# A change to a kernel

A Trainium2 kernel in raw Bass. Each change is traced through the code before it is run; then its result is given, and at the end why.

## The inputs

From the reference program:

~~~python
D_MODEL = 1024
BATCH = 1
SEQ = 256
DEPTH = 1
POOL_WIDTH = D_MODEL // 2
POOL_WINDOWS = (2, 4, 8, 16)
N_POOL_GROUPS = 4
POOL_GROUP = POOL_WIDTH // N_POOL_GROUPS
HEAD_DIM = 64
N_Q_HEADS = (D_MODEL // 2) // HEAD_DIM
N_KV_HEADS = N_Q_HEADS // 4
Q_PER_KV = N_Q_HEADS // N_KV_HEADS
ATTN_WIDTH = N_Q_HEADS * HEAD_DIM
KV_WIDTH = N_KV_HEADS * HEAD_DIM
WINDOW = 128
BLOCK = 128
N_BUCKETS = 32
MAX_DISTANCE = 128
N_EXPERTS = 32
TOP_K = 4
D_FF = D_MODEL
SWIGLU_LIMIT = 7.0
SWIGLU_ALPHA = 1.702
RMS_EPS = 1e-5
IN_WIDTH = POOL_WIDTH + ATTN_WIDTH + 2 * KV_WIDTH + 2 * D_MODEL
SPLITS = (POOL_WIDTH,
          POOL_WIDTH + ATTN_WIDTH,
          POOL_WIDTH + ATTN_WIDTH + KV_WIDTH,
          POOL_WIDTH + ATTN_WIDTH + 2 * KV_WIDTH,
          POOL_WIDTH + ATTN_WIDTH + 2 * KV_WIDTH + D_MODEL)
kernel_name = "hybrid_pool_swa_sink_moe"
_drawn_inputs = setup_inputs
def setup_inputs(seed: int = 0) -> dict:
    key = jax.random.key(seed)
    ks = jax.random.split(key, 20)
    f32 = jnp.float32
    n = lambda k, shape, s: jax.random.normal(k, shape, f32) * s
    return {
        "x": n(ks[0], (BATCH, SEQ, D_MODEL), 1.0),
        "norm1_g": 1.0 + n(ks[1], (DEPTH, D_MODEL), 0.02),
        "w_in": n(ks[2], (DEPTH, D_MODEL, IN_WIDTH), D_MODEL ** -0.5),
        "pool_w": n(ks[3], (DEPTH, N_POOL_GROUPS, POOL_GROUP, POOL_GROUP), POOL_GROUP ** -0.5),
        "pool_scale": 1.0 + n(ks[4], (DEPTH, POOL_WIDTH), 0.02),
        "w_pool_proj": n(ks[5], (DEPTH, POOL_WIDTH, D_MODEL), POOL_WIDTH ** -0.5),
        "sinks": n(ks[6], (DEPTH, N_Q_HEADS), 1.0),
        "w_attn_proj": n(ks[7], (DEPTH, ATTN_WIDTH, D_MODEL), ATTN_WIDTH ** -0.5),
        "w_out": n(ks[8], (DEPTH, D_MODEL, D_MODEL), D_MODEL ** -0.5),
        "norm2_g": 1.0 + n(ks[9], (DEPTH, D_MODEL), 0.02),
        "w_router": n(ks[10], (DEPTH, D_MODEL, N_EXPERTS), D_MODEL ** -0.5),
        "b_router": n(ks[11], (DEPTH, N_EXPERTS), 0.01),
        "w_up": n(ks[12], (DEPTH, N_EXPERTS, D_MODEL, 2 * D_FF), D_MODEL ** -0.5),
        "b_up": n(ks[13], (DEPTH, N_EXPERTS, 2 * D_FF), 0.01),
        "w_down": n(ks[14], (DEPTH, N_EXPERTS, D_FF, D_MODEL), D_FF ** -0.5),
        "b_down": n(ks[15], (DEPTH, N_EXPERTS, D_MODEL), 0.01),
        "rel_bias": n(ks[16], (N_BUCKETS, N_Q_HEADS), 0.5),
        "final_g": 1.0 + n(ks[17], (D_MODEL,), 0.02),
    }
def setup_inputs(seed=0):
    import zlib
    import numpy as np
    out = dict(_drawn_inputs(seed))
    spreads = {}
    factors = {'sinks': 2.829, 'b_up': 8.0, 'b_down': 8.0, 'final_g': 2.871}
    for name, (base, spread) in spreads.items():
        noise = np.random.default_rng([zlib.crc32(name.encode()), seed]).standard_normal(out[name].shape)
        drawn = base * np.exp(spread * noise) if base else spread * noise
        out[name] = __import__('jax').numpy.asarray(drawn.astype(out[name].dtype))
    for name, factor in factors.items():
        out[name] = (out[name] * factor).astype(out[name].dtype)
    return out
~~~

## The kernel

This version passes the check below. Parts that the changes do not touch are left out, as marked.

~~~python
import math
from contextlib import ExitStack
import numpy as np
import concourse.bass as bass
from concourse import mybir
F32 = mybir.dt.float32
I32 = mybir.dt.int32
ALU = mybir.AluOpType
ACT = mybir.ActivationFunctionType
AX = mybir.AxisListType
P = 128
D = 1024
SEQ = 256
TT = SEQ // P
KD = D // P
# ... lines 16 to 19 left out
HEADS, KV_HEADS, HD = 8, 2, 64
ATTN_WIDTH = HEADS * HD
KW = ATTN_WIDTH // P
WINDOW = 128
N_BUCKETS, MAX_DISTANCE = 32, 128
MASKED = -1e30
E, TOP_K = 32, 4
LIMIT, ALPHA, EPS = 7.0, 1.702, 1e-5
SLOTS = P // 2
PASSES = E // 2
ROUNDS = SEQ // SLOTS - 1
LISTED = 16
NJ, CH = 4, 512
CF = CH // 2
UNRANKED = 1024.0
R = 10
SLOT = KD * CH
LANDED = 16
BIAS_PASS = 2
C_U, C_KV, C_Q, C_GP, W_POOL, C_GPA, W_ATTN, C_GA, C_GA2, W_OUT0, W_OUT1 = range(11)
MIXER_LOADS = 11
W_IN_LOAD = [C_U, C_Q, C_KV, C_GP, C_GPA, C_GA, C_GA2]
GATE_POOL_AT = POOL_WIDTH + ATTN_WIDTH + 2 * KV_HEADS * HD
GATE_ATTN_AT = GATE_POOL_AT + D
KK, MH = 4, 2
UP_LOADS = 2 * KK
LOADS = UP_LOADS + 2 * MH
EXPERTS_AT = MIXER_LOADS + 1
# ... lines 48 to 54 stand in the diff
    return 4 * (kk // 2) + 2 * e + kk % 2 if in_pairs(g) else 2 * kk + e
def down_place(g, m, e):
    return UP_LOADS + (2 * e + m if in_pairs(g) else 2 * m + e)
def down_row(g, i):
    return i % 2 if in_pairs(g) else (i - UP_LOADS) // 2
def up_row(g, i):
    return 2 * (i // 4) + i % 2 if in_pairs(g) else i // 2
def count_landed():
    loads = [len(range(slot, MIXER_LOADS, R)) for slot in range(R)]
# ... lines 64 to 70 stand in the diff
                at[g, i] = at[g, i - 1]
            else:
                loads[slot] += 1
                at[g, i] = slot, loads[slot]
    return at, loads
LANDED_AT, LANDED_LOADS = count_landed()
UNITS = ([(f"xT{m}", "act") for m in range(4)]
         + [("rstd_rows", "hT"), ("bias_rows", "dve")]
         + [("u0", "dve"), ("u1", "dve"), ("kv", "dve"), ("q0", "act"), ("q1", "act")]
         + [("pool0", "act"), ("pool1", "act")]
         + [(f"scores1_{i}", "dve") for i in range(4)] + [(f"scores0_{i}", "dve") for i in range(2)]
         + [(f"gate_pool{c}", "dve") for c in range(KD - 1)]
# ... lines 83 to 103 left out
def hybrid_block_kernel(nc, x, norm1_g, w_in, pool_w, pool_scale, w_pool_proj, sinks, w_attn_proj,
# ... lines 105 to 109 left out
    skew = nc.dram_tensor("skew", [HEADS, 3 * WINDOW], F32, kind="Internal").ap()
    with ExitStack() as ctx:
        def sb(name, shape, dt=F32):
            return ctx.enter_context(nc.sbuf_tensor(name, shape, dt))
        def sem(name):
            return ctx.enter_context(nc.semaphore(name))
        ring = sb("ring", [P, R, SLOT])
        bank = [ctx.enter_context(nc.psum_tensor(f"bank{i}", [P, CH], F32)) for i in range(8)]
# ... lines 118 to 122 left out
        hidT = h_buf[:, D:2 * D].rearrange("p (k s) -> p k s", k=KD)
# ... lines 124 to 140 left out
        xgT = z_buf[:, :].rearrange("p (k s) -> p k s", k=KD)
# ... lines 142 to 155 left out
        ones, before = row_buf[:, 0:P], row_buf[:, P:2 * P]
# ... lines 157 to 204 left out
        full = [sem(f"slot{i}_full") for i in range(R)]
        x_loaded = [sem("x0_loaded"), sem("x1_loaded")]
        g2_loaded, g1_turned, g1_ready, w_u_begun = sem("g2_loaded"), sem("g1_turned"), sem("g1_ready"), sem("w_u_begun")
        rows2_freed, rows3_freed, second_landed = sem("rows2_freed"), sem("rows3_freed"), [sem("second0_landed"), sem("second1_landed")]
        begun, begun_copied, logits_done = sem("begun"), sem("begun_copied"), sem("logits_done")
        parts_done, parts_copied = sem("parts_done"), sem("parts_copied")
        third_landed = [sem("third0_landed"), sem("third1_landed")]
# ... lines 212 to 233 left out
        up_done, cols_done = sem("up_done"), sem("cols_done")
        glu_ready, lin_ready = sem("glu_ready"), sem("lin_ready")
        sigmoid_ready, gated_ready = sem("sigmoid_ready"), sem("gated_ready")
        hid_ready = sem("hid_ready")
        hidT_done, hidT_copied = sem("hidT_done"), sem("hidT_copied")
        down_done = sem("down_done")
# ... lines 240 to 246 stand in the diff
        bias_done, bias_added = sem("bias_done"), sem("bias_added")
        y0_copied, y1_copied = sem("y0_copied"), sem("y1_copied")
        ids_ready = sem("ids_ready")
        pick_ready, spread_ready, rows_ready = sem("pick_ready"), sem("spread_ready"), sem("rows_ready")
        gather_done, xg_copied = sem("gather_done"), sem("xg_copied")
        spreadT_done, spreadT_copied = sem("spreadT_done"), sem("spreadT_copied")
        scatter_done = sem("scatter_done")
        added = sem("added")
# ... lines 255 to 265 left out
        def load_at(n):
            return full[n % R], LANDED * (n // R + 1)
        up_banks, down_banks, turn_bank, gather_bank = bank[0:4], bank[4:6], bank[6], bank[7]
        def scatter_bank(q, last):
            return bank[(6, 7, 4, 5)[q] if last else (6, 4, 5, 7)[q]]
        def gate_bufs(j, last):
            at = m_buf if j % 2 and last else swi
# ... lines 273 to 280 stand in the diff
            def load_w_in(n, c):
                wide = min(CH, w_in_d.shape[1] - c * CH)
                sp.dma_start(ring[:, n % R, 0:KD * wide].rearrange("p (k n) -> p k n", k=KD),
                             w_in_d[:, c * CH:c * CH + wide].rearrange("(k p) n -> p k n", p=P)).then_inc(full[n % R], LANDED)
            def load_rows(n, src):
                sp.dma_start(ring[:, n % R, :].rearrange("p (k n) -> p k n", n=D),
                             src.rearrange("(k p) n -> p k n", p=P)).then_inc(full[n % R], LANDED)
            def load_expert(slot, load, pair):
                dst = ring[:, slot, :]
                if load < UP_LOADS:
                    kk, e = load // 2, load % 2
                    src = w_up_d[bass.ds(pair * 2 + e, 1)].rearrange("e (p k) n -> p (e k n)", p=P)
                    sp.dma_start(dst, src[:, kk * SLOT:(kk + 1) * SLOT]).then_inc(full[slot], LANDED)
                else:
                    m, e = (load - UP_LOADS) // 2, load % 2
# ... lines 296 to 302 stand in the diff
                else:
                    src = w_down_d[2 * g + e:2 * g + e + 1].rearrange("e (p k) n -> p (e k n)", p=P)
                sp.dma_start(ring[:, slot:slot + 2, :].rearrange("p s n -> p (s n)"), src).then_inc(full[slot], LANDED)
            def load_half(slot, g, load, h, landed):
                part = slice(h * SLOT // 2, (h + 1) * SLOT // 2)
                e = load % 2
                if load < UP_LOADS:
                    src = w_up_d[2 * g + e:2 * g + e + 1].rearrange("e (p k) n -> p (e k n)", p=P)
                    src = src[:, (load // 2) * SLOT:(load // 2 + 1) * SLOT]
                else:
                    m = (load - UP_LOADS) // 2
                    src = w_down_d[2 * g + e:2 * g + e + 1, m * CH:(m + 1) * CH, :].rearrange("e (p k) n -> p (e k n)", p=P)
                sp.dma_start(ring[:, slot, part], src[:, part]).then_inc(landed, 16)
            def load_tail():
                src = w_down_d[2 * LAST:2 * LAST + 2, CH:2 * CH, :].rearrange("e (p k) n -> p e k n", p=P)
# ... lines 318 to 324 stand in the diff
            w_u = w_in_d[:, 0:CH].rearrange("(h k p) n -> h p k n", h=2, p=P)
            for h, landed in enumerate((w_u_begun, full[C_U])):
                sp.dma_start(ring[:, C_U, h * SLOT // 2:(h + 1) * SLOT // 2].rearrange("p (k n) -> p k n", n=CH), w_u[h]).then_inc(landed, 16)
            for n in (C_KV, C_Q, C_GP):
# ... lines 329 to 332 left out
            sp.wait_ge(unit_done, UNIT["pool1"] + 1)
            for j in range(NJ):
                sp.dma_start(bup[j * E:(j + 1) * E, :], b_up[0][:, j * CH:(j + 1) * CH]).then_inc(bup_loaded, 16)
            sp.wait_ge(unit_done, UNIT["attn1"] + 1)
            load_w_in(C_GA, W_IN_LOAD.index(C_GA))
            load_w_in(C_GA2, W_IN_LOAD.index(C_GA2))
            load_rows(W_OUT0, w_out[0][0:CH, :])
            load_rows(W_OUT1, w_out[0][CH:D, :])
# ... lines 341 to 349 stand in the diff
                elif kk == KK - 1:
                    sp.wait_ge(cols_done, NJ * (g + 1))
                else:
                    sp.wait_ge(up_done, (KK - 1) * g + kk + 1)
            for load in (0, 1, 2, 9, 3, 5, 4, 6, 7, 8):
                sp.wait_ge(unit_done, UNIT[last_use[load]] + 1)
                if load == 6:
# ... lines 357 to 364 stand in the diff
                    if in_pairs(g):
                        if load % 2 == 0:
                            wait_freed(g, load)
                            wait_freed(g, load + 1)
# ... lines 369 to 398 stand in the diff
                with sp.Fori(0, extras) as t:
                    pair = sp.value_load(x_pair[0:1, bass.ds(t, 1)], min_val=0, max_val=PASSES - 1)
                    for load in range(LOADS):
                        if load < R:
                            sp.wait_ge(down_done, (t + PASSES) * MH)
                        else:
                            sp.wait_ge(up_done, (t + PASSES) * (KK - 1) + 1)
# ... lines 406 to 412 stand in the diff
                sp.dma_start(out_d[t][:, CH:D], result[:, t, CH:D]).then_inc(stored, 16)
            sp.wait_ge(stored, 16 * 4)
        @block.gpsimd
        def _(pool):
# ... lines 417 to 427 left out
            nc.gpsimd.iota(ids_i, pattern=[[1, SLOTS]], base=0, channel_multiplier=0).then_inc(consts, 1)
# ... lines 429 to 434 left out
            back = bass.AP(skew.tensor, 0, [[1, P], [3 * WINDOW, HEADS], [1, 2 * WINDOW]])
            nc.gpsimd.dma_start(band, back).then_inc(band_loaded, 16)
            src = uT
            for step in range(NG):
# ... lines 439 to 442 left out
                dst, far = sums[step % 2], 1 << step
# ... lines 444 to 451 left out
            for j in range(NJ):
                glu, lin, sig = gate_bufs(j, True)
                pool.wait_ge(gated_ready, LAST * NJ + (j + 1))
                pool.wait_ge(sigmoid_ready, LAST * NJ + (j + 1))
                nc.gpsimd.tensor_tensor(hid[:, j * CF:(j + 1) * CF], lin, sig, ALU.mult).then_inc(hid_ready, 1)
            pool.wait_ge(extra_ready, 1)
            extras = pool.value_load(n_extra[0:1, 0:1], min_val=0, max_val=LISTED)
            pool.wait_ge(fin_loaded, 16)
            for t in range(TT):
                pool.wait_ge(added, (extras + PASSES) * 4 + (t - 3))
                nc.gpsimd.tensor_tensor(result[:, t, 0:CH], acc[:, t, 0:CH], fin_g[:, 0:CH], ALU.mult).then_inc(scaled_ready, 1)
        @block.scalar
        def _(act):
# ... lines 465 to 474 left out
            for t in range(TT):
                act.wait_ge(x_loaded[t], 16)
                link(nc.scalar.activation(squares[:, t, :], acc[:, t, :], ACT.Square, accum_out=ss[:, t:t + 1]))
                nc.scalar.activation(std[:, t:t + 1], ss[:, t:t + 1], ACT.Sqrt, bias=eps,
                                     scale=1.0 / D).then_inc(std_ready, 1)
# ... lines 480 to 517 left out
            for i in range(1, 6, 2):
                u = UNIT[f"probsT{i}"]
                act.wait_ge(unit_done, u + 1)
                dst = probsT1[:, 2 * i:2 * i + 2] if i < 4 else probsT0[:, 4 * (i - 4):4 * (i - 4) + 4]
                dst = dst.rearrange("p h k q -> p (h k q)") if i < 4 else dst.rearrange("p h q -> p (h q)")
                nc.scalar.copy(dst, bank[u % 8][:, :]).then_inc(emptied["act"], 1)
# ... lines 524 to 526 left out
            nc.scalar.copy(x1T[:, KD // 2:KD, :], xT[:, KD // 2:KD, :]).then_inc(xT_moved, 1)
# ... lines 528 to 535 left out
            nc.scalar.activation(std[:, 0:TT], bank[UNIT["squares"] % 8][:, 0:TT], ACT.Sqrt, bias=eps,
                                 scale=1.0 / D).then_inc(std_ready, TT)
            act.wait_ge(rstd_ready, 2 * TT)
            for j in range(4):
                t, half = j % 2, j // 2
                act.wait_ge(unit_done, UNIT[f"back{j}"] + 1)
# ... lines 542 to 545 left out
            for j in range(NJ):
                act.dma_start(bdn[j * E:(j + 1) * E, :], b_down[0][:, j * CF:(j + 1) * CF]).then_inc(bdn_loaded, 16)
            act.wait_ge(centred, 1)
            nc.scalar.activation(expd, dist_max, ACT.Exp).then_inc(expd_ready, 1)
            link(nc.scalar.activation(warm, eps, ACT.Sigmoid))
            def copy_spreadT(g, last=False):
                act.wait_ge(spreadT_done, g + 1)
                nc.scalar.copy(spreadT_of(last), down_banks[0][:, 0:SEQ]).then_inc(spreadT_copied, 1)
# ... lines 554 to 560 stand in the diff
                    nc.scalar.copy(gateT, down_banks[1][:, 0:SEQ]).then_inc(gateT_copied, 1)
                for j in range(NJ):
# ... lines 563 to 574 stand in the diff
                with act.Fori(0, extras) as t:
                    act_pass(t + PASSES)
            with act.Else():
                pass
            link(nc.scalar.activation(warm, eps, ACT.Sqrt))
            for n in range(2):
                for t in range(TT):
                    act.wait_ge(added, (extras + PASSES) * 4 + (2 * n + t - 3))
                    link(nc.scalar.activation(squares[:, t, n * CH:(n + 1) * CH], acc[:, t, n * CH:(n + 1) * CH], ACT.Square,
# ... lines 584 to 587 left out
                    else:
                        nc.scalar.activation(std[:, t:t + 1], ss_half[:, t, 1:2], ACT.Sqrt, bias=late_bias[:, t:t + 1],
                                             scale=1.0 / D).then_inc(std_ready, 1)
            for t in range(TT):
                act.wait_ge(rstd_ready, 2 * TT + t + 1)
                act.wait_ge(scaled_ready, t + 1)
                nc.scalar.activation(result[:, t, 0:CH], result[:, t, 0:CH], ACT.Copy, scale=rstd[:, t:t + 1]).then_inc(result0_ready, 1)
            for t in range(TT):
                act.wait_ge(result0_ready, t + 1)
                act.dma_start(out_d[t][:, 0:CH], result[:, t, 0:CH]).then_inc(stored, 16)
        @block.tensor
        def _(pe):
            def begin(name):
# ... lines 601 to 706 left out
            for i in range(2):
# ... lines 708 to 711 left out
                for hp in (2 * i, 2 * i + 1):
                    at = (hp % 2) * SEQ
# ... lines 714 to 790 left out
            def gather(g, lo, hi, b, done):
                pe.wait_ge(pick_ready, g + 1)
                for k in range(lo, hi):
                    for t in range(TT):
                        ins = nc.tensor.matmul(b[:, (k - lo) * P:(k - lo + 1) * P], x1r[:, t, k * P:(k + 1) * P],
                                               pick[:, t, :], start=(t == 0), stop=(t == TT - 1))
                ins.then_inc(done, 1)
# ... lines 798 to 812 left out
            def up_bias(g):
                pe.wait_ge(rows_ready, g + 1)
                for j in range(NJ):
                    nc.tensor.matmul(up_banks[j][:, :], row_buf[j * E:(j + 1) * E, 0:P], bup[j * E:(j + 1) * E, :], start=True,
                                     stop=False, skip_group_check=True)
            def turn_hid(g, m, pairs):
                pe.wait_ge(hid_ready, g * NJ + (NJ if pairs else 2 * (m + 1)))
                if m >= 1:
                    pe.wait_ge(hidT_copied, g * MH + m)
                for c in range(4):
                    part = hid[:, 4 * m + c::KD] if pairs else hid[:, m * CH + c:(m + 1) * CH:4]
                    ins = nc.tensor.transpose(turn_bank[:, c * P:(c + 1) * P], part, ident[:, :])
                ins.then_inc(hidT_done, 1)
            def scatter(g, q, last=False, late=False):
                t, n = q % 2, q // 2
                if t == 0:
                    pe.wait_ge(*((y0_copied, g + 1) if n == 0 else (y1_copied, 2 * g + 2)))
                to = up_banks[q] if late else scatter_bank(q, last)
                nc.tensor.matmul(to[:, :], spreadT_of(last)[:, t * P:(t + 1) * P], y[:, n * CH:(n + 1) * CH],
                                 start=True, stop=True).then_inc(scatter_done, 1)
            def gather_second(g):
                pe.wait_ge(xg_copied, g * 2 + 1)
                gather(g, 4, 8, gather_bank, gather_done)
            def finish_pass_before(g):
                gather_second(g)
                for q in range(4):
# ... lines 839 to 857 stand in the diff
                        if kk == 0:
                            pe.wait_ge(begun_copied, 1)
                        if kk == 1:
                            pe.wait_ge(xg_copied, 1)
                        if kk == 2:
                            turn_spread(g)
                            pe.wait_ge(xg_copied, 2)
# ... lines 865 to 871 stand in the diff
                    if biased and kk == 3:
                        pe.wait_ge(bdn_loaded, 16 * NJ)
                        pe.wait_ge(spreadT_copied, g + 1)
                        pe.wait_ge(gateT_copied, 1)
                        for t in range(TT):
                            down_bias(t)
                    if kk < KK - 1:
                        for k in (2 * kk, 2 * kk + 1):
                            if second and kk <= 1:
                                pe.wait_ge((second_landed + third_landed)[k], 32)
                            for j in range(NJ):
                                ins = up(k, j, w)
                            if first:
                                ins.then_inc((rows_freed, up_done, rows2_freed, up_done, rows3_freed, up_done)[k], 1)
                            if first and k == 0:
                                pe.wait_ge(*emptied_at("served"))
                                gather(g, 2, 4, turn_bank, gather_done)
                            if first and k == 2:
                                gather(g, 4, 8, gather_bank, gather_done)
                        if not first:
# ... lines 892 to 904 stand in the diff
                                ins = up(k, j, w)
# ... lines 906 to 976 stand in the diff
            pe.wait_ge(bup_loaded, 16 * NJ)
            up_bias(0)
            def main_load(g):
                def slot_load(load):
                    place, row = (up_place, load // 2) if load < UP_LOADS else (down_place, (load - UP_LOADS) // 2)
# ... lines 982 to 992 stand in the diff
            with pe.If(extras > 0):
                with pe.Fori(0, extras) as t:
                    def slot_load(load):
                        slot = extra_slots[load]
                        landed = LANDED_LOADS[slot]
                        pe.wait_ge(full[slot], t * (LANDED * extra_slots.count(slot))
                                   + LANDED * (landed + extra_slots[:load + 1].count(slot)))
                        return ring[:, slot, :]
                    pe.wait_ge(added, (t + PASSES) * 4)
# ... lines 1002 to 1008 left out
        def _(dve):
# ... lines 1010 to 1019 left out
            def invert_std(t, first):
                dve.wait_ge(std_ready, first + t + 1)
# ... lines 1022 to 1100 left out
            for i in range(0, 6, 2):
                b = unit(f"probsT{i}")
                dst = probsT1[:, 2 * i:2 * i + 2] if i < 4 else probsT0[:, 4 * (i - 4):4 * (i - 4) + 4]
                dst = dst.rearrange("p h k q -> p (h k q)") if i < 4 else dst.rearrange("p h q -> p (h q)")
# ... lines 1105 to 1176 left out
            def build_rows(pair):
                nc.vector.tensor_copy(rows, ident_e[:, bass.ds(pair * 2, 2)].unsqueeze(2).broadcast_to([P, 2, SLOTS])).then_inc(rows_ready, 1)
# ... lines 1179 to 1181 left out
            def copy_xg(g, n, b):
                dve.wait_ge(gather_done, g * 2 + (n + 1))
                scale_xg(4 * n, 4 * n + 4, b).then_inc(xg_copied, 1)
            def add(q, last=False, late=False):
                t, n = q % 2, q // 2
                nc.vector.tensor_tensor(acc[:, t, n * CH:(n + 1) * CH], acc[:, t, n * CH:(n + 1) * CH],
                                        (up_banks[q] if late else scatter_bank(q, last))[:, :], ALU.add).then_inc(added, 1)
            def add_bias(t):
                dve.wait_ge(bias_done, TT)
                for j in range(NJ):
                    ins = nc.vector.tensor_tensor(acc[:, t, j * CF:(j + 1) * CF], acc[:, t, j * CF:(j + 1) * CF],
                                                  bank[4 + j][:, t * CF:(t + 1) * CF], ALU.add)
                ins.then_inc(bias_added, 1)
            def prepare(g):
                build_pick(g + 1)
                dve.wait_ge(up_done, KK - 1 if g == FIRST else g * (KK - 1) + 1)
# ... lines 1198 to 1203 stand in the diff
                    sets = 2 if last else 1
                    dve.wait_ge(cols_done, g * NJ + (j + 1))
                    if j >= sets:
                        dve.wait_ge(hid_ready, g * NJ + (j + 1 - sets))
                    pairs = up_banks[j][:, :].rearrange("p (f two) -> p f two", two=2)
                    nc.vector.tensor_scalar(glu, pairs[:, :, 0], LIMIT, None, ALU.min).then_inc(glu_ready, 1)
                    nc.vector.tensor_scalar(lin, pairs[:, :, 1], -LIMIT, LIMIT, ALU.max, ALU.min).then_inc(lin_ready, 1)
                    dve.wait_ge(lin_ready, g * NJ + (j + 1))
                    nc.vector.scalar_tensor_tensor(lin, lin, 1.0, glu, ALU.add, ALU.mult).then_inc(gated_ready, 1)
                    if last:
                        continue
                    dve.wait_ge(gated_ready, g * NJ + (j + 1))
                    dve.wait_ge(sigmoid_ready, g * NJ + (j + 1))
# ... lines 1217 to 1236 stand in the diff
                    dve.wait_ge(added, g * 4)
                for q in range(4):
                    dve.wait_ge(scatter_done, g * 4 + (q + 1))
                    add(q, last)
# ... lines 1241 to 1245 left out
            scale_xg(0, 2, gather_bank).then_inc(begun_copied, 1)
# ... lines 1247 to 1252 left out
            nc.vector.tensor_copy(gate4, gate[:, :, :].unsqueeze(2).broadcast_to([P, TT, NJ, E])).then_inc(gate4_ready, 1)
            dve.wait_ge(gather_done, 1)
# ... lines 1255 to 1265 left out
            for r in range(ROUNDS):
                part = slice(r * PASSES, (r + 1) * PASSES)
# ... lines 1268 to 1280 left out
            extras = dve.value_load(n_extra[0:1, 0:1], min_val=0, max_val=LISTED)
# ... lines 1282 to 1327 left out
~~~

## The check

Each version is built for the chip and then run in the instruction-level simulator with its race detector on. The run must end, and the outputs must be finite and agree with the reference within bounds. A version can fail by a data race, a semaphore race, a deadlock, NaN or inf, wrong values, a read of memory that it has not written, or a refusal by the build. The simulator fills memory that was never written with NaN and refuses most reads of bytes that still belong to an earlier tile.

## Change 1, to the kernel above

~~~diff
--- before.py
+++ after.py
@@ -48,7 +48,15 @@
 ALL_LOADS = EXPERTS_AT + PASSES * LOADS
 FIRST, LAST = 0, PASSES - 1
 IN_PARTS = ([(FIRST, LOADS - 2), (FIRST, LOADS - 1), (FIRST + 1, 0), (FIRST + 1, 1), (FIRST + 1, 2), (FIRST + 1, 3)]
-            + [(LAST, load) for load in range(UP_LOADS - 2, LOADS)])
+            + [(LAST, load) for load in range(UP_LOADS, LOADS)])
+def position(g, i):
+    if g < LAST - 1:
+        return g * LOADS + i
+    begin, later = (LAST - 1) * LOADS, g - (LAST - 1)
+    if i < UP_LOADS:
+        return begin + later * UP_LOADS + i
+    return begin + 2 * UP_LOADS + later * (LOADS - UP_LOADS) + i - UP_LOADS
+ORDER = sorted(((g, i) for g in range(PASSES) for i in range(LOADS)), key=lambda load: position(*load))
 def in_pairs(g):
     return FIRST + 1 < g < LAST - 2
 def up_place(g, kk, e):
@@ -64,7 +72,7 @@
     at = {}
     for g in range(PASSES):
         for i in range(LOADS):
-            slot = (EXPERTS_AT + g * LOADS + i) % R
+            slot = (EXPERTS_AT + position(g, i)) % R
             if (g, i) in IN_PARTS:
                 continue
             if in_pairs(g) and i % 2:
@@ -240,7 +248,6 @@
         down0_done = sem("down0_done")
         rows_freed = sem("rows_freed")
         early_landed = [sem("early0_landed"), sem("early1_landed")]
-        last_up_landed = [sem("last_up0_landed"), sem("last_up1_landed")]
         last_down_landed = [sem("last_down0_landed"), sem("last_down1_landed")]
         tail_landed = [sem(f"tail{i}_landed") for i in range(4)]
         gate4_ready, gateT_done, gateT_copied = sem("gate4_ready"), sem("gateT_done"), sem("gateT_copied")
@@ -273,8 +280,8 @@
             return [at[:, n * CF:(n + 1) * CF] for n in range(3)]
         def spreadT_of(last):
             return gateT if last else spreadT
-        def slot_of(load):
-            return (EXPERTS_AT + load) % R
+        def slot_of(g, i):
+            return (EXPERTS_AT + position(g, i)) % R
         block = ctx.enter_context(nc.Block())
         @block.sync
         def _(sp):
@@ -296,7 +303,7 @@
                     src = w_down_d[bass.ds(pair * 2 + e, 1), m * CH:(m + 1) * CH, :].rearrange("e (p k) n -> p (e k n)", p=P)
                     sp.dma_start(dst, src).then_inc(full[slot], LANDED)
             def load_two(g, i):
-                slot, e = slot_of(g * LOADS + i), (i // 2) % 2
+                slot, e = slot_of(g, i), (i // 2) % 2
                 if i < UP_LOADS:
                     kk = 2 * (i // 4)
                     src = w_up_d[2 * g + e:2 * g + e + 1].rearrange("e (p k) n -> p (e k n)", p=P)[:, kk * SLOT:(kk + 2) * SLOT]
@@ -318,7 +325,7 @@
                 pieces = [(slice(0, 2), slice(0, D)), (slice(2, 3), slice(0, D)), (slice(3, 4), slice(0, CH)), (slice(3, 4), slice(CH, D))]
                 for (ks, cols), landed in zip(pieces, tail_landed):
                     for e in range(2):
-                        dst = ring[:, slot_of(LAST * LOADS + LOADS - 2 + e), :].rearrange("p (k n) -> p k n", n=D)
+                        dst = ring[:, slot_of(LAST, LOADS - 2 + e), :].rearrange("p (k n) -> p k n", n=D)
                         sp.dma_start(dst[:, ks, cols], src[:, e, ks, cols]).then_inc(landed, 16)
             for t in range(TT):
                 sp.dma_start(acc[:, t, :], x_d[t]).then_inc(x_loaded[t], 16)
@@ -341,9 +348,7 @@
             last_use = ["q1", "gate_pool5", "gate_pool7", "gate_attn1", "gate_attn7", "gate_attn5",
                         "gate_attn7", "gate_attn7", "outT3", "gate_pool1"]
             def wait_freed(g, load):
-                back = load - R
-                if back < 0:
-                    back, g = back + LOADS, g - 1
+                g, back = ORDER[position(g, load) - R]
                 m, kk = down_row(g, back), up_row(g, back)
                 if back >= UP_LOADS:
                     sp.wait_ge(down_done, MH * g + m + 1)
@@ -357,8 +362,8 @@
                     sp.wait_ge(xT_moved, 2)
                 if load == 7:
                     sp.wait_ge(w_out0_done, 1)
-                load_expert(slot_of(load), load, FIRST)
-            for g in range(PASSES):
+                load_expert(slot_of(FIRST, load), load, FIRST)
+            for g in range(LAST - 1):
                 for load in range(R if g == FIRST else 0, LOADS):
                     if (g, load) in IN_PARTS:
                         continue
@@ -369,30 +374,33 @@
                             load_two(g, load)
                         continue
                     wait_freed(g, load)
-                    load_expert(slot_of(g * LOADS + load), load, g)
+                    load_expert(slot_of(g, load), load, g)
                 if g == FIRST:
                     for h in range(2):
                         sp.wait_ge((rows_freed, up_done)[h], 1)
                         for load in (LOADS - 2, LOADS - 1):
-                            load_half(slot_of(load), g, load, h, early_landed[h])
+                            load_half(slot_of(g, load), g, load, h, early_landed[h])
                     for h in range(2):
                         sp.wait_ge((rows2_freed, up_done)[h], 1 + h)
                         for load in range(2):
-                            load_half(slot_of(LOADS + load), g + 1, load, h, second_landed[h])
+                            load_half(slot_of(g + 1, load), g + 1, load, h, second_landed[h])
                     for h in range(2):
                         sp.wait_ge((rows3_freed, up_done)[h], 1 + 2 * h)
                         for load in range(2, 4):
-                            load_half(slot_of(LOADS + load), g + 1, load, h, third_landed[h])
-                if g == LAST:
-                    for load, landed in ((UP_LOADS - 2, last_up_landed), (UP_LOADS, last_down_landed)):
-                        for e in range(2):
-                            wait_freed(g, load + e)
-                        for h in range(2):
-                            for e in range(2):
-                                load_half(slot_of(g * LOADS + load + e), g, load + e, h, landed[h])
-                    for e in range(2):
-                        wait_freed(g, LOADS - 2 + e)
-                    load_tail()
+                            load_half(slot_of(g + 1, load), g + 1, load, h, third_landed[h])
+            for g, load in ORDER[(LAST - 1) * LOADS:]:
+                if (g, load) in IN_PARTS:
+                    continue
+                wait_freed(g, load)
+                load_expert(slot_of(g, load), load, g)
+            for e in range(2):
+                wait_freed(LAST, UP_LOADS + e)
+            for h in range(2):
+                for e in range(2):
+                    load_half(slot_of(LAST, UP_LOADS + e), LAST, UP_LOADS + e, h, last_down_landed[h])
+            for e in range(2):
+                wait_freed(LAST, LOADS - 2 + e)
+            load_tail()
             sp.wait_ge(extra_ready, 1)
             extras = sp.value_load(n_extra[0:1, 0:1], min_val=0, max_val=LISTED)
             with sp.If(extras > 0):
@@ -406,7 +414,7 @@
                         load_expert((ALL_LOADS + load - LOADS) % R, load, pair)
             with sp.Else():
                 pass
-            sp.wait_ge(up_done, (extras + PASSES) * (KK - 1) - 1)
+            sp.wait_ge(cols_done, (extras + PASSES) * NJ)
             sp.dma_start(fin_g, final_g.partition_broadcast(P)).then_inc(fin_loaded, 16)
             for t in range(TT):
                 sp.wait_ge(result1_ready, t + 1)
@@ -554,7 +562,10 @@
             def copy_hidT(g, m):
                 act.wait_ge(hidT_done, g * MH + (m + 1))
                 nc.scalar.copy(hidT[:, 4 * m:4 * m + 4, :].rearrange("p k s -> p (k s)"), turn_bank[:, :]).then_inc(hidT_copied, 1)
-            def act_pass(g, biased=False, last=False):
+            def copy_y0(g):
+                act.wait_ge(down0_done, g + 1)
+                nc.scalar.copy(y[:, 0:CH], down_banks[0][:, :]).then_inc(y0_copied, 1)
+            def act_pass(g, biased=False, last=False, early=False):
                 copy_spreadT(g, last)
                 if biased:
                     act.wait_ge(gateT_done, 1)
@@ -563,12 +574,14 @@
                     glu, lin, sig = gate_bufs(j, last)
                     act.wait_ge(glu_ready, g * NJ + (j + 1))
                     nc.scalar.activation(sig, glu, ACT.Sigmoid, scale=ALPHA).then_inc(sigmoid_ready, 1)
+                if last:
+                    copy_y0(g - 1)
                 for m in range(MH):
                     copy_hidT(g, m)
-                act.wait_ge(down0_done, g + 1)
-                nc.scalar.copy(y[:, 0:CH], down_banks[0][:, :]).then_inc(y0_copied, 1)
+                if not early:
+                    copy_y0(g)
             for g in range(PASSES):
-                act_pass(g, biased=(g == BIAS_PASS), last=(g == LAST))
+                act_pass(g, biased=(g == BIAS_PASS), last=(g == LAST), early=(g == LAST - 1))
             act.wait_ge(extra_ready, 1)
             extras = act.value_load(n_extra[0:1, 0:1], min_val=0, max_val=LISTED)
             with act.If(extras > 0):
@@ -839,19 +852,22 @@
                     if q == 3:
                         pe.wait_ge(xg_copied, g * 2 + 2)
                     scatter(g - 1, q)
-            def pe_pass(g, slot_load, following, split=False, first=False, second=False, pairs=False, biased=False, later=False, early=False):
-                def scatter_late(g, q):
-                    pe.wait_ge(lin_ready, g * NJ + q + 1)
-                    scatter(g - 1, q, late=True)
-                def up(k, j, w):
-                    for e in range(2):
-                        ins = nc.tensor.matmul(up_banks[j][e * SLOTS:(e + 1) * SLOTS, :], xgT[:, k, e * SLOTS:(e + 1) * SLOTS],
-                                               w[e].rearrange("p (k n) -> p k n", k=2)[:, k % 2, j * CH:(j + 1) * CH],
-                                               start=False, stop=(k == KD - 1), skip_group_check=True)
-                    return ins
+            def up(k, j, w):
+                for e in range(2):
+                    ins = nc.tensor.matmul(up_banks[j][e * SLOTS:(e + 1) * SLOTS, :], xgT[:, k, e * SLOTS:(e + 1) * SLOTS],
+                                           w[e].rearrange("p (k n) -> p k n", k=2)[:, k % 2, j * CH:(j + 1) * CH],
+                                           start=False, stop=(k == KD - 1), skip_group_check=True)
+                return ins
+            def down(k, n, w):
+                for e in range(2):
+                    ins = nc.tensor.matmul(down_banks[n][e * SLOTS:(e + 1) * SLOTS, :], hidT[:, k, e * SLOTS:(e + 1) * SLOTS],
+                                           w[e].rearrange("p (k n) -> p k n", k=4)[:, k % 4, n * CH:(n + 1) * CH],
+                                           start=(k == 0), stop=(k == KD - 1), skip_group_check=True)
+                return ins
+            def pe_up(g, slot_load, first=False, second=False, biased=False, later=False, last=False):
                 for kk in range(KK):
-                    if split and kk == KK - 1 or second and kk <= 1:
-                        w = [ring[:, slot_of(g * LOADS + 2 * kk + e), :] for e in range(2)]
+                    if second and kk <= 1:
+                        w = [ring[:, slot_of(g, 2 * kk + e), :] for e in range(2)]
                     else:
                         w = [slot_load(2 * kk + e) for e in range(2)]
                     if first:
@@ -865,7 +881,7 @@
                     elif kk % 2 == 0:
                         pe.wait_ge(xg_copied, g * 2 + (kk // 2 + 1))
                     if not first and kk == 2:
-                        pe.wait_ge(*((y0_copied, g) if split else (added, g * 4)))
+                        pe.wait_ge(added, (g - 1 if last else g) * 4)
                         turn_spread(g)
                     if biased and kk == 2:
                         turn_gate()
@@ -892,13 +908,6 @@
                             ins.then_inc(up_done, 1)
                         if later and kk == 0:
                             finish_pass_before(g)
-                    elif split:
-                        for k in (2 * kk, 2 * kk + 1):
-                            pe.wait_ge(last_up_landed[k % 2], 32)
-                            for j in range(NJ):
-                                ins = up(k, j, w)
-                                if k == KD - 1:
-                                    ins.then_inc(cols_done, 1)
                     else:
                         for j in range(NJ):
                             for k in (2 * kk, 2 * kk + 1):
@@ -906,71 +915,80 @@
                             ins.then_inc(cols_done, 1)
                 if biased:
                     pe.wait_ge(bias_added, 2)
+            def pe_down(g, slot_load, turn=None, first=False):
+                pe.wait_ge(hidT_copied, g * MH + 1)
+                pe.wait_ge(spreadT_copied, g + 1)
+                w = [slot_load(UP_LOADS + e) for e in range(2)]
+                if turn is None:
+                    pe.wait_ge(hidT_copied, g * MH + 2)
+                for k in range(4):
+                    for n in range(2):
+                        ins = down(k, n, w)
+                ins.then_inc(down_done, 1)
+                if turn is not None:
+                    turn()
+                    pe.wait_ge(hidT_copied, g * MH + 2)
+                if first:
+                    for h in range(2):
+                        pe.wait_ge(early_landed[h], 32)
+                    w = [ring[:, slot_of(g, LOADS - 2 + e), :] for e in range(2)]
+                else:
+                    w = [slot_load(UP_LOADS + 2 + e) for e in range(2)]
+                for n in range(2):
+                    for k in range(4, 8):
+                        ins = down(k, n, w)
+                    ins.then_inc((down0_done, down_done)[n], 1)
+            def pe_down_last(g):
+                pe.wait_ge(hidT_copied, g * MH + 2)
+                pe.wait_ge(spreadT_copied, g + 1)
+                w = [ring[:, slot_of(g, UP_LOADS + e), :] for e in range(2)]
+                for k in range(4):
+                    if k % 2 == 0:
+                        pe.wait_ge(last_down_landed[k // 2], 32)
+                    for n in range(2):
+                        ins = down(k, n, w)
+                ins.then_inc(down_done, 1)
+                w = [ring[:, slot_of(g, LOADS - 2 + e), :] for e in range(2)]
+                for k in (4, 5, 6):
+                    if k != 5:
+                        pe.wait_ge(tail_landed[(k - 3) // 2], 32)
+                    for n in range(2):
+                        down(k, n, w)
+                for n in range(2):
+                    pe.wait_ge(tail_landed[2 + n], 32)
+                    ins = down(7, n, w)
+                    ins.then_inc((down0_done, down_done)[n], 1)
+            def pe_pass(g, slot_load, following, first=False, second=False, pairs=False, biased=False, later=False):
+                pe_up(g, slot_load, first, second, biased, later)
                 if following and pairs:
                     gather(g + 1, 0, 4, gather_bank, gather_done)
-                if split:
-                    scatter_late(g, 0)
                 turn_hid(g, 0, pairs)
                 if following and not pairs:
                     gather(g + 1, 0, 4, gather_bank, gather_done)
-                if split:
-                    scatter_late(g, 1)
-                    scatter_late(g, 2)
-                    turn_hid(g, 1, pairs)
-                    scatter_late(g, 3)
-                pe.wait_ge(hidT_copied, g * MH + 1)
-                pe.wait_ge(spreadT_copied, g + 1)
-                def down(k, n, w):
-                    for e in range(2):
-                        ins = nc.tensor.matmul(down_banks[n][e * SLOTS:(e + 1) * SLOTS, :], hidT[:, k, e * SLOTS:(e + 1) * SLOTS], w[e],
-                                               start=(k == 0), stop=(k == KD - 1), skip_group_check=True)
-                    return ins
-                if split:
-                    w = [ring[:, slot_of(g * LOADS + UP_LOADS + e), :].rearrange("p (k n) -> p k n", k=4) for e in range(2)]
+                pe_down(g, slot_load, turn=lambda: turn_hid(g, 1, pairs), first=first)
+                if following:
+                    up_bias(g + 1)
                 else:
-                    w = [slot_load(UP_LOADS + e).rearrange("p (k n) -> p k n", k=4) for e in range(2)]
-                for k in range(4):
-                    if split and k % 2 == 0:
-                        pe.wait_ge(last_down_landed[k // 2], 32)
-                    if split and k == 0:
-                        pe.wait_ge(hidT_copied, g * MH + 2)
-                    for n in range(2):
-                        ins = down(k, n, [w[e][:, k, n * CH:(n + 1) * CH] for e in range(2)])
-                ins.then_inc(down_done, 1)
-                if not split:
-                    turn_hid(g, 1, pairs)
-                if early:
-                    gather_second(g + 1)
-                pe.wait_ge(hidT_copied, g * MH + 2)
-                if split:
-                    w = [ring[:, slot_of(g * LOADS + LOADS - 2 + e), :].rearrange("p (k n) -> p k n", k=4) for e in range(2)]
-                    for k in (4, 5, 6):
-                        if k != 5:
-                            pe.wait_ge(tail_landed[(k - 3) // 2], 32)
-                        for n in range(2):
-                            down(k, n, [w[e][:, k % 4, n * CH:(n + 1) * CH] for e in range(2)])
-                    for n in range(2):
-                        pe.wait_ge(tail_landed[2 + n], 32)
-                        ins = down(7, n, [w[e][:, 3, n * CH:(n + 1) * CH] for e in range(2)])
-                        ins.then_inc((down0_done, down_done)[n], 1)
                     for q in range(4):
-                        scatter(g, q, last=True)
-                else:
-                    if first:
-                        for h in range(2):
-                            pe.wait_ge(early_landed[h], 32)
-                        w = [ring[:, slot_of(LOADS - 2 + e), :].rearrange("p (k n) -> p k n", k=4) for e in range(2)]
-                    else:
-                        w = [slot_load(UP_LOADS + 2 + e).rearrange("p (k n) -> p k n", k=4) for e in range(2)]
-                    for n in range(2):
-                        for k in range(4, 8):
-                            ins = down(k, n, [w[e][:, k % 4, n * CH:(n + 1) * CH] for e in range(2)])
-                        ins.then_inc((down0_done, down_done)[n], 1)
-                    if following:
-                        up_bias(g + 1)
-                    else:
-                        for q in range(4):
-                            scatter(g, q)
+                        scatter(g, q)
+            def pe_last_two(loads):
+                a, b = LAST - 1, LAST
+                pe_up(a, loads[0], later=True)
+                gather(b, 0, 4, gather_bank, gather_done)
+                turn_hid(a, 0, False)
+                turn_hid(a, 1, False)
+                gather_second(b)
+                up_bias(b)
+                pe_up(b, loads[1], last=True)
+                pe_down(a, loads[0])
+                turn_hid(b, 0, False)
+                for q in range(4):
+                    pe.wait_ge(lin_ready, b * NJ + q + 1)
+                    scatter(a, q, late=True)
+                turn_hid(b, 1, False)
+                pe_down_last(b)
+                for q in range(4):
+                    scatter(b, q, last=True)
             pe.wait_ge(*emptied_at("back3"))
             keep_warm(gather_bank, 2)
             gather(0, 0, 2, gather_bank, begun)
@@ -982,11 +1000,12 @@
                     i = place(g, row, load % 2)
                     slot, loads = LANDED_AT[g, i]
                     pe.wait_ge(full[slot], LANDED * loads)
-                    return ring[:, slot_of(g * LOADS + i), :]
+                    return ring[:, slot_of(g, i), :]
                 return slot_load
-            for g in range(PASSES):
-                pe_pass(g, main_load(g), following=(g < LAST), split=(g == LAST), first=(g == FIRST), second=(g == FIRST + 1), pairs=in_pairs(g),
-                        biased=(g == BIAS_PASS), later=(FIRST < g < LAST), early=(g == LAST - 1))
+            for g in range(LAST - 1):
+                pe_pass(g, main_load(g), following=True, first=(g == FIRST), second=(g == FIRST + 1), pairs=in_pairs(g),
+                        biased=(g == BIAS_PASS), later=(g > FIRST))
+            pe_last_two([main_load(LAST - 1), main_load(LAST)])
             pe.wait_ge(extra_ready, 1)
             extras = pe.value_load(n_extra[0:1, 0:1], min_val=0, max_val=LISTED)
             extra_slots = [(ALL_LOADS + load - LOADS) % R for load in range(LOADS)]
@@ -1198,6 +1217,11 @@
                 build_rows(g + 1)
                 dve.wait_ge(spreadT_done, g + 1)
                 build_spread(g + 1, g + 1)
+            def copy_y1(g):
+                dve.wait_ge(down_done, g * MH + MH)
+                for i in range(2):
+                    part = slice(i * CF, (i + 1) * CF)
+                    nc.vector.tensor_copy(y[:, CH + part.start:CH + part.stop], down_banks[1][:, part]).then_inc(y1_copied, 1)
             def dve_pass(g, following, last=False):
                 for j in range(NJ):
                     glu, lin, sig = gate_bufs(j, last)
@@ -1217,20 +1241,15 @@
                     nc.vector.tensor_tensor(hid[:, j * CF:(j + 1) * CF], lin, sig, ALU.mult).then_inc(hid_ready, 1)
                 if following:
                     copy_xg(g + 1, 0, gather_bank)
-                def copy_y1():
-                    dve.wait_ge(down_done, g * MH + MH)
-                    for i in range(2):
-                        part = slice(i * CF, (i + 1) * CF)
-                        nc.vector.tensor_copy(y[:, CH + part.start:CH + part.stop], down_banks[1][:, part]).then_inc(y1_copied, 1)
+                if following and g + 1 == LAST:
+                    copy_xg(g + 1, 1, gather_bank)
+                    return
                 if last:
+                    copy_y1(g - 1)
                     for q in range(4):
                         dve.wait_ge(scatter_done, (g - 1) * 4 + (q + 1))
                         add(q, late=True)
-                if following and g + 1 == LAST:
-                    copy_xg(g + 1, 1, gather_bank)
-                    copy_y1()
-                    return
-                copy_y1()
+                copy_y1(g)
                 if following:
                     copy_xg(g + 1, 1, gather_bank)
                 if last:
~~~

### Trace

1. Hunks in order.
   - `IN_PARTS` loses loads 6 and 7 of pass 15. `position` and `ORDER` are new.
   - `count_landed` takes its slot from `position`, so `LANDED_AT` and `LANDED_LOADS` change.
   - The semaphores `last_up_landed` go. `slot_of` takes `(g, i)`.
   - `load_two`, `load_tail` and the first loads use the new `slot_of`.
   - `wait_freed` looks up `ORDER[position(g, load) - R]`.
   - SP: passes 0 to 13 keep their loop, passes 14 and 15 follow `ORDER`, then the halves and the tail. The `fin_g` load waits on `cols_done`.
   - ACT: `copy_y0` is split out, and y0 of pass 14 is copied inside pass 15, before the two hidT copies.
   - PE: `pe_up`, `pe_down`, `pe_down_last` and `pe_last_two` are new. The up work of pass 15 precedes the down work of pass 14.
   - DVE: `copy_y1(14)` moves into pass 15.

2. Positions and slots. `LOADS` = 8 + 4 = 12, `R` = 10, `EXPERTS_AT` = 12, `LAST` = 15, and the slot is (12 + position) % 10.
   - First trip: (0,0) is position 0, slot 2.
   - Middle: (7,0) is position 84, slot 6, as before the change.
   - Pass 14 up: positions 168 to 175, slots 0 to 7.
   - Pass 15 up: positions 176 to 183, slots 8, 9, 0 to 5.
   - Pass 14 down: positions 184 to 187, slots 6, 7, 8, 9.
   - Pass 15 down: positions 188 to 191, slots 0 to 3.

   Each (g, i) has its own position, so `ORDER` is a permutation of 192 entries. `load_two` needs two adjacent slots, but `in_pairs` covers only passes 2 to 12, whose even positions give even slots. That layout is unchanged.

3. Does `wait_freed` name the right previous occupant?
   - (14,0): 168 - 10 = 158, which is (13,2).
   - (15,0): 166, which is (13,10).
   - (14,8): 174, which is (14,6), so `cols_done` 60.
   - (14,10): 176, which is (15,0); `up_row` gives kk = 0, so `sp.wait_ge(up_done, ...)` asks for 3·15 + 0 + 1 = 46.
   - (15,11): 181, which is (15,5), kk = 2, so `up_done` 48.

   Each is the load that last held the slot. Reuse of the ring is guarded by consumption.

4. Do the landed counts follow the new issue order? `count_landed` still runs `for g in range(PASSES): for i in range(LOADS):` and does `loads[slot] += 1` in that order. SP issues the last two passes with `for g, load in ORDER[(LAST - 1) * LOADS:]`. The two orders differ wherever a pass 14 down load shares a slot with a pass 15 up load. Slots 6 and 7 are safe: pass 15 up does not use them, and (14,6) and (14,7) precede (14,8) and (14,9) in both orders. Slots 8 and 9 are shared by (14,10) with (15,0) and by (14,11) with (15,1).

5. Slot 8 counted by hand.
   - Mixer load 8 contributes 1.
   - Expert positions 6, 16, ..., 166 contribute 17. None is in `IN_PARTS`, whose early positions are 10 to 15, and all are even, so the paired passes count each once. The total is 18.
   - `count_landed` meets (14,10) first and gives it 19, then gives (15,0) 20.
   - SP issues position 176, (15,0), first, so that transfer takes `full[8]` to 19 · 16 = 304. Position 186, (14,10), takes it to 320.

   Each of these loads increments `full[slot]` by `LANDED` = 16. The Trainium skill, on DMA completion, says that only the full increment of 16 shows that all the data has landed, so no partial value helps.

6. Can PE pass `pe_up(15)` at kk = 0? `w = [slot_load(2 * kk + e) for e in range(2)]` reaches `pe.wait_ge(full[slot], LANDED * loads)` with 16 · 20 = 320 on slot 8. The value stands at 304 until (14,10) is issued. SP issues (14,10) only after `up_done` reaches 46. Passes 0 to 14 give 3 each, 45 in all: pass 0 through the three `up_done` entries of its tuple, the others through `ins.then_inc(up_done, 1)` for kk 0 to 2. Number 46 is the increment at kk = 0 of pass 15, behind the very wait in question. Slot 9 has the same inversion for (15,1).

7. Could another increment of `full[8]` break the cycle? The halves and the tail use `last_down_landed` and `tail_landed`. The extra passes load on SP after these loads, behind the blocked wait. Pass 0 parts use `early_landed`. The mixer load is already counted. Nothing printed adds the missing 16. PE waits for SP and SP waits for PE, on every schedule.

8. Does anything stop the kernel before that point? In `pe_last_two`, `turn_hid(a, 1, False)` waits `hidT_copied` 14·2 + 1, which ACT supplies. `gather_second(b)` waits for the first xg copy, which `copy_xg(g + 1, 0, gather_bank)` supplies before DVE returns. `up_bias(15)` overwrites `up_banks` after `turn_hid` has waited for `hid_ready` 60, so the DVE reads are over. Its `rows_ready` 16 comes from `prepare`, whose call lies in an omitted part.

9. Remaining places, past the block. `pe_down(14)` waits `spreadT_copied` for 15, while `turn_spread(15)` has already run and `copy_spreadT` reads `down_banks[0]` for count 16. The printed waits leave the first down matmul unordered against that ACT read, a possible bank conflict if `turn_spread`, not printed, fills that bank. For y0, ACT's `copy_y0(14)` waits `down0_done` 15, which `pe_down(14)` gives, and the scatter waits `y0_copied` 15; that chain closes. The `fin_g` wait, 4 per pass, matches the `cols_done` count.

10. Weighing. The inverted counts on slots 8 and 9 stop PE at the first up matmul of pass 15, before the suspect read of `down_banks[0]` in step 9. The first is certain on any schedule, the second only possible. The forecast is a deadlock between PE, waiting for 320 on `full[8]`, and SP, waiting for 46 on `up_done`.

Verdict before the run: it deadlocks (chance of passing: 3 in 100).

### Result

The version deadlocked.

~~~text
DeadlockException: Deadlock detected!
simulate(): machine quiescent with 20 timeline(s) still parked — deadlock:
  core 0 I-1004: parked on SemWait { wait: SyncWait { sync_type: semaphore, id: 205, ant_name: Some("spreadT_done"), wait_mode: sem_ge_imm, wait_value: Some(16), wait_reg: None }, receive_overhead_ns: 8 }
  core 0 I-387: parked on SemWait { wait: SyncWait { sync_type: semaphore, id: 172, ant_name: Some("up_done"), wait_mode: sem_ge_imm, wait_value: Some(46), wait_reg: None }, receive_overhead_ns: 0 }
  core 0 I-4095: parked on SemWait { wait: SyncWait { sync_type: semaphore, id: 108, ant_name: Some("slot8_full"), wait_mode: sem_ge_imm, wait_value: Some(320), wait_reg: None }, receive_overhead_ns: 12 }
  core 0 I-5645: parked on SemWait { wait: SyncWait { sync_type: semaphore, id: 173, ant_name: Some("cols_done"), wait_mode: sem_ge_imm, wait_value: Some(61), wait_reg: None }, receive_overhead_ns: 7 }
[cut]
~~~

## Trying a fix

Steps 4 to 6 found it: the message's `slot8_full` 320 is `count_landed` counting (14,10) before (15,0), while SP, parked on `up_done` 46, issues by `ORDER`. Counting must follow `ORDER`. Step 9's unordered read of `down_banks[0]` needs `spreadT_copied` 16 before `pe_down(a, ...)`.

~~~diff
--- before.py
+++ after.py
@@ -71,14 +71,13 @@
     loads = [len(range(slot, MIXER_LOADS, R)) for slot in range(R)]
     at = {}
-    for g in range(PASSES):
-        for i in range(LOADS):
-            slot = (EXPERTS_AT + position(g, i)) % R
-            if (g, i) in IN_PARTS:
-                continue
-            if in_pairs(g) and i % 2:
-                at[g, i] = at[g, i - 1]
-            else:
-                loads[slot] += 1
-                at[g, i] = slot, loads[slot]
+    for g, i in ORDER:
+        slot = (EXPERTS_AT + position(g, i)) % R
+        if (g, i) in IN_PARTS:
+            continue
+        if in_pairs(g) and i % 2:
+            at[g, i] = at[g, i - 1]
+        else:
+            loads[slot] += 1
+            at[g, i] = slot, loads[slot]
     return at, loads
 LANDED_AT, LANDED_LOADS = count_landed()
@@ -981,4 +980,5 @@
                 up_bias(b)
                 pe_up(b, loads[1], last=True)
+                pe.wait_ge(spreadT_copied, b + 1)
                 pe_down(a, loads[0])
                 turn_hid(b, 0, False)
~~~

Now (15,0) and (15,1) get count 19 on slots 8 and 9, and (14,10) and (14,11) get 20, as SP issues them; final totals stay the same. The added wait asks for copy 16, whose source `turn_spread(15)` is already issued by PE, and ACT needs nothing from `pe_down(14)` before it, so it closes no cycle. The remaining risk is a buffer or bank shared in omitted lines, now reached for the first time. Chance of passing: 84 in 100.

The patched version passed the check.

The run confirms that both patched places together pass; it was not run on a chip, and no run tested the added wait alone. The counts given above, 19 and then 20, are right for slot 8 only. In passes 2 to 12 `load_two` signals only the even slot, so slot 9 counts mixer load 9 and positions 7, 17, 157 and 167, five in all; (15,1) then gets 6 and (14,11) gets 7. The patch cures the deadlock and keeps the new order of passes 14 and 15. `pe_down(14)` now gives up its overlap with ACT's copy number 16. The earlier copy, number 15, stays ordered before `turn_spread(15)` through ACT's order and the `hidT_copied` wait in `turn_hid(a, 1, False)`, and also through `sigmoid_ready` and the `hid_ready` waits in `turn_hid`. No printed wait orders the read of copy 16 before the down matmuls without the added line, but the body of `turn_spread` is left out, so the need for that line is not fully shown.

## Why change 1 failed

The deciding rule comes from the code: a wait's threshold must count the loads in the order in which they are issued into that slot. Before the change, `slot = (EXPERTS_AT + g * LOADS + i) % R` and the loops of SP reached the loads of each slot in the same order, so the counts agreed.

The second rule is that a bank may be overwritten only after its last reader is done. Formerly each pass's `spreadT_copied` wait preceded its own down matmuls, and no later `turn_spread` came between. A chip would hang on the counts too, since the Trainium skill names an unsatisfiable set of semaphore waits as a cause of hangs; not run.

The trace in hindsight. The forecast was right. Steps 4 to 6 decided it.

Step 8 rested on the unprinted call of `prepare`, and step 9 on the unprinted `turn_spread`. The deadlock came before the down work of pass 14, so that result does not settle step 9's doubt about `down_banks[0]`. The patched version closes that gap with `pe.wait_ge(spreadT_copied, b + 1)`, but no run had the corrected counts without this wait, so the doubt is not confirmed as a failure either.

To carry over. When a change reorders loads into a shared ring, check that the table giving each load its cumulative semaphore count walks the same order as the issuing queue, by counting one slot that two reordered loads share.
